# A change to a kernel

A Trainium2 kernel in raw Bass. Each change is traced through the code before it is run; then its result is given, and at the end why.

## The inputs

From the reference program:

~~~python
D_MODEL = 1024
BATCH = 1
SEQ = 1024
DEPTH = 1
DEC_BATCH = 8
DEC_SEQ = 4
PAST_LEN = 4096
PAGE_SIZE = 128
C_CONV = D_MODEL
CONV_WIDTH = 31
N_HEADS = 8
QK_NOPE = 128
QK_ROPE = 64
V_DIM = 128
Q_LORA = 384
KV_LORA = 256
ROPE_THETA = 10000.0
Q_BLOCK = 128
ATTN_SCALE = (QK_NOPE + QK_ROPE) ** -0.5
D_FF = 2816
FFN_CONV_WIDTH = 3
DN_ALPHA = (2.0 * DEPTH) ** 0.25
DN_BETA = (8.0 * DEPTH) ** -0.25
LN_EPS = 1e-5
RMS_EPS = 1e-6
SPLIT_Q = 2 * C_CONV
SPLIT_KV = SPLIT_Q + Q_LORA
SPLIT_KR = SPLIT_KV + KV_LORA
SPLIT_GATE = SPLIT_KR + QK_ROPE
IN_WIDTH = SPLIT_GATE + 2 * D_MODEL
POOL_NUM, POOL_DEN = 5, 4
kernel_name = 'hybrid_conformer_mla_convffn_deepnorm_step'
~~~

The reference program's inputs, by name, type and shape:

~~~text
x_prompt: float32 [1, 1024, 1024]
x_sample: float32 [8, 4, 1024]
cache_kv_latent: float32 [1, 320, 128, 256]
cache_k_rope: float32 [1, 320, 128, 64]
state_conv: float32 [1, 8, 30, 1024]
state_ffn_conv: float32 [1, 8, 2, 5632]
page_table: int32 [8, 32]
w_in: float32 [1, 1024, 4800]
b_in: float32 [1, 4800]
conv_dw_w: float32 [1, 31, 1024]
conv_dw_b: float32 [1, 1024]
conv_ln_g: float32 [1, 1024]
conv_ln_b: float32 [1, 1024]
w_conv_out: float32 [1, 1024, 1024]
q_norm_g: float32 [1, 384]
w_uq: float32 [1, 384, 1536]
kv_norm_g: float32 [1, 256]
w_uk: float32 [1, 256, 8, 128]
w_uv: float32 [1, 256, 8, 128]
w_mla_out: float32 [1, 1024, 1024]
w_mix_out: float32 [1, 1024, 1024]
ln1_g: float32 [1, 1024]
ln1_b: float32 [1, 1024]
w_up: float32 [1, 1024, 5632]
ffn_dw_w: float32 [1, 3, 5632]
ffn_dw_b: float32 [1, 5632]
w_down: float32 [1, 2816, 1024]
ln2_g: float32 [1, 1024]
ln2_b: float32 [1, 1024]
~~~

## The kernel

This version passes the check below. Parts that the changes do not touch are left out, as marked.

~~~python
from contextlib import ExitStack
import numpy as np
import concourse.bass as bass
from concourse import mybir
F32 = mybir.dt.float32
F32R = mybir.dt.float32r
BF16 = mybir.dt.bfloat16
I32 = mybir.dt.int32
ALU = mybir.AluOpType
ACT = mybir.ActivationFunctionType
AX = mybir.AxisListType
P = 128
D = 1024
S = 1024
NB, NT = 8, 4
NS = NB * NT
T = S + NS
CW = 31
FW = 3
H = 8
DN, DR, DV = 128, 64, 128
QL, KL = 384, 256
# ... lines 23 to 25 left out
SCALE = (DN + DR) ** -0.5
# ... lines 27 to 30 left out
C_KR = C_KV + KL
C_G = C_KR + DR
NEG = -1.0e30
MT = D // P
CH = T // 3
# ... lines 36 to 39 left out
V_A, V_GL, V_Q, V_KV, V_KR = 0, 8, 16, 19, 21
V_GA, V_GB, V_CB, V_LG, V_LB, V_QG, V_KG, V_FB = 22, 30, 38, 46, 54, 62, 65, 67
# ... lines 42 to 44 left out
def program(nc, A, O):
    ctx = ExitStack()
    with ctx:
        base0 = (nc.sbuf_base + 63) // 64 * 64
        top = nc.sbuf_usable_end
        def at(name, shape, dt, off):
            size = int(np.prod(shape[1:])) * (2 if dt == BF16 else 4)
            assert base0 + off + size <= top, (name, base0 + off + size, top)
            return nc.alloc_sbuf_tensor_at(name, shape, dt, offset=base0 + off)
        def sem(name):
            return ctx.enter_context(nc.semaphore(name))
        ident = at("ident", [P, P], F32, 0)
# ... lines 57 to 65 left out
        R0 = 4480
# ... lines 67 to 73 left out
        N3 = N2 + 2 * H
# ... lines 75 to 92 left out
        Z = R1 + 4 * XB
# ... lines 94 to 109 left out
        ps6 = ctx.enter_context(nc.psum_tensor("ps6", [P, 6, 512], F32))
        psx = [ps6[:, 0:3, :], ps6[:, 3:6, :]]
        pst = ctx.enter_context(nc.psum_tensor("pst", [P, 2, 512], F32))
        def acc(j):
            return psx[j % 2][:, :, 0:CH]
        def dram(name, shape):
            return nc.dram_tensor(name, shape, F32, kind="Internal").ap()
# ... lines 117 to 127 left out
        X0 = R1
# ... lines 129 to 158 left out
        qsr = at("qsr", [P, H, NS], F32, Z + 26112)
        cnr = at("cnr", [NS, KL], F32, Z + 27136)
        mnew = at("mnew", [H * NT, NB, NS], F32, Z + 28160)
        cnT = at("cnT", [P, 2, NS], F32, Z + 29184)
        krT = at("krT", [P, NS], F32, Z + 29440)
# ... lines 164 to 168 left out
        rinv = at("rinv", [P, 8], F32, Z + 29856)
        HT = H * NT
# ... lines 171 to 179 stand in the diff
        qlr = at("qlr", [P, 2, KL], F32, A0 + 40960)
        selb = at("selb", [P, NB, HT], F32, A0 + 40960)
# ... lines 182 to 188 stand in the diff
        lsg = at("lsg", [P, 2, NB], F32, A0 + 50688)
        ltg = at("ltg", [P, NB], F32, A0 + 50752)
        fac = at("fac", [P, NB], F32, A0 + 50816)
        nmb = at("nmb", [NB, HT], F32, A0 + 50880)
        dfb = at("dfb", [NB, 4, HT], F32, A0 + 51008)
        efb = at("efb", [NB, 4, HT], F32, A0 + 51520)
        tfb = at("tfb", [NB, 4, HT], F32, A0 + 52032)
        lfb = at("lfb", [NB, HT], F32, A0 + 52544)
        rfb = at("rfb", [NB, HT], F32, A0 + 52672)
        ffb = at("ffb", [NB, 4, HT], F32, A0 + 52800)
        qall = at("qall", [P, 3, NB, HT], F32, A0 + 55552)
        pn = at("pn", [NS, HT], F32, Z + 31904)
# ... lines 201 to 206 left out
        wuvp = at("wuvp", [P, 2, H * DV], F32, A0 + 16384)
# ... lines 208 to 335 left out
        qr_t = sem("q_rope_terms")
# ... lines 337 to 351 left out
        wuv_in = sem("w_uv_in")
        c_in_q = [[sem(f"cache{j}_in{g}") for g in range(4)] for j in range(2)]
        k_in = [sem(f"cache_rope_in{g}") for g in range(4)]
        ql_t = sem("w_uk_or_sample_down_parts_in_psum")
        ql_r = sem("w_uk_or_sample_down_parts_read")
        ql_p = sem("q_latent_done")
# ... lines 358 to 365 stand in the diff
        nw_done = sem("new_scores_done")
# ... lines 367 to 373 stand in the diff
        cm_v = sem("combine_steps_vector")
        cm_a = sem("combine_steps_scalar")
# ... lines 376 to 462 left out
        w_in_v = A["w_in"].rearrange("l (k p) c -> p (l k) c", p=P)
        w_co_v = A["w_conv_out"].rearrange("l (k p) c -> p (l k) c", p=P)
        def slot3(t, n):
            return t[:, n % t.shape[1], :].rearrange("p (k c) -> p k c", c=P)
        def split(x):
            return x.rearrange("p (c n) -> p c n", n=CH)
# ... lines 469 to 476 stand in the diff
        CV = count("d p q a b v e f " + " ".join(f"u{k} n{k}" for k in range(MT)))
        CS = count(" ".join(f"sq{m}" for m in range(MT)) + " sd br0 br1 br2 " + " ".join(f"x{k}" for k in range(MT)))
# ... lines 479 to 492 left out
        T_ADD0, T_HI0, T_LO0 = (max(x.values()) for x in (VS, AS, GS))
        RR_IN0, F_IN0 = 16 * MT, [48, 32, 32, 32] + 4 * [8 * MT]
# ... lines 495 to 501 stand in the diff
        BN = {str(t): n for t, n in ((0, 2), (1, 4), (8, 6), (2, 8), (3, 10), (4, 15), (5, 16), (6, 17), (7, 18))}
        PA = count(" ".join(f"c11{t}" for t in range(TH)) + " u23 u20 u43 u21 u40 u22 u41 u42 "
                   + " ".join(f"c12{t}" for t in range(TH)) + " u30 u31 c220 u32 c221 u33 c222 c223 "
                   + " ".join(f"c21{t}" for t in range(TH)))
        p_bank = (pst[:, :, :], ps6[:, 0:2, :], ps6[:, 2:4, :], ps6[:, 4:6, :])
# ... lines 507 to 509 left out
        d_bank = ((ps6[:, 2, :], ps6[:, 3, :], ps6[:, 0, :], ps6[:, 1, :]),
                  (pst[:, 0, :], pst[:, 1, :], ps6[:, 4, :], ps6[:, 5, :]))
        d_tile = lambda e, t: d_bank[e % 2][t]
# ... lines 513 to 523 stand in the diff
        def score_block(i):
            n = (i + 1) * P
# ... lines 526 to 532 left out
        def _(sp):
# ... lines 534 to 536 left out
            for t in range(9):
# ... lines 538 to 543 left out
                if t < 8:
                    sp.dma_start(xrow[t % 4][:, :], A["x_prompt"][0, t * P:(t + 1) * P, :]).then_inc(x_in[t % 4], 16)
                else:
                    sp.dma_start(xrow[0][0:NS, :], A["x_sample"].rearrange("b t c -> (b t) c")).then_inc(x_in[0], 16)
                if t == 0:
                    sp.dma_start(ident[:, :], A["c_ident"]).then_inc(c_in, 16)
            row = lambda v: v.rearrange("l (r p) -> (l r) p", p=P)
            rows = [(0, row(A["b_in"][:, 0:C_KR])), (V_GA, row(A["b_in"][:, C_G:])),
# ... lines 552 to 556 left out
            for c, w, f in kr_parts:
                sp.dma_start(vrow[V_KR:V_KR + 1, c:c + w], A["b_in"][:, C_KR + f:C_KR + f + w]).then_inc(v_in, 16)
# ... lines 559 to 564 left out
            sp.dma_start(maskc[:, :], A["c_mask"]).then_inc(c2_in, 16)
            for t in (2, 3):
                load(t, w_in_v[:, :, gate_cols[t]:gate_cols[t] + P])
            sp.dma_start(wrow[:, :], A["w_mix_out"][0, 0:P, :]).then_inc(wr_in, 16)
# ... lines 569 to 580 left out
            for m in range(1, MT):
# ... lines 582 to 590 left out
                sp.dma_start(wrow[:, :], A["w_mix_out"][0, m * P:(m + 1) * P, :]).then_inc(wr_in, 16)
# ... lines 592 to 765 left out
            def y_store(t):
                n = tile_n(t)
                dst = O["y_p"][0, t * P:(t + 1) * P, :] if t < 8 else O["y_s"].rearrange("b t c -> (b t) c")
# ... lines 769 to 836 left out
        def _(act):
            def hi(n):
                act.wait_ge(raw_in[n % RAW], 16 * (n // RAW + 1))
                act.wait_ge(w_used, n + 1)
                nc.scalar.activation(whi[:, n % HL, :], wraw[:, n % RAW, :], ACT.Copy).then_inc(hi_done, 1)
# ... lines 842 to 876 left out
            for m in range(MT):
                s = m % 2
                past = lambda t: 1 if m >= CSUM and t % 2 == 0 else 0
                for t in range(4):
# ... lines 881 to 901 left out
                    elif t == 1:
                        if m == MT - 2:
                            act.wait_ge(ffn_out, TW_OUT)
                        nc.scalar.activation(split(sg[s][:, :]), acc(1), ACT.Sigmoid,
                                             bias=vec[:, m + V_GL:m + V_GL + 1]).then_inc(free[1], 1)
# ... lines 907 to 953 left out
            def swish(m):
# ... lines 955 to 957 left out
                step(f"x{m}", nc.scalar.activation(tmp[m % 2][:, :], u[:, m, :], ACT.Silu, scale=vec[:, V_LG + m:V_LG + m + 1],
                                                   bias=vec[:, V_LB + m:V_LB + m + 1]))
# ... lines 960 to 1083 left out
            def act_second_rope(h):
                act.wait_ge(proj_done, 2 * h + 1)
                for to, p0, n in ((0, DR, DR), (DR, DR + 32, 32), (DR + 32, DR, 32)):
                    ins = nc.scalar.activation(split(qrb[to:to + n, :]), psx[0][p0:p0 + n, :, 0:CH], ACT.Copy, scale=SCALE)
# ... lines 1088 to 1096 left out
            def act_exp_row(h, i):
# ... lines 1098 to 1100 left out
                nc.scalar.activation(prob_block(i, pbuf[i % 3][:, 0:n]), score_block(i), ACT.Exp, bias=nmx[:, i:i + 1],
                                     accum_out=rs[:, i:i + 1]).then_inc(free[i % 2], 1)
# ... lines 1103 to 1120 left out
            def act_head(h, s, more, i2):
# ... lines 1122 to 1153 left out
                else:
# ... lines 1155 to 1157 left out
                    for r in range(4):
                        act.wait_ge(ql_t, r + 1)
                        nc.scalar.activation(wukT[:, 2 * r:2 * r + 2, :, :].rearrange("p h k n -> p (h k n)"),
                                             psx[r // 2][:, r % 2, :], ACT.Copy).then_inc(ql_r, 1)
                act_out(h, 3)
            act.sem_inc(o_read, 2)
# ... lines 1164 to 1169 left out
            with act.Fori(0, H // 2 - 1) as i:
                for s in range(2):
                    act_head(2 * i + s, s, True, i)
# ... lines 1173 to 1228 stand in the diff
            act.wait_ge(cm_p, 3)
            nc.scalar.activation(olr[:, 0, :], psx[1][:, 0, 0:KL], ACT.Copy).then_inc(cm_a, 1)
            values_hi((MT - 1,), slice(EARLY, S))
            act.wait_ge(cm_p, 4)
            nc.scalar.activation(ol[:, 0, :, :].rearrange("p h (b t) -> p b h t", b=NB),
                                 pst[:, 0, 0:NB * HT].rearrange("p (b h t) -> p b h t", h=H, b=NB), ACT.Copy).then_inc(cm_a, 1)
# ... lines 1235 to 1247 left out
            def said(ins, sem_, name, table):
                told[name] = told.get(name, 0) + 1
                assert len(told) == table[name], name
                ins.then_inc(sem_, 1)
            def step(name, ins):
                said(ins, l1_s, name, AS)
            def square(m):
# ... lines 1255 to 1258 left out
                dst = tmp[m % 2] if m else stat
# ... lines 1260 to 1272 left out
            def biased(c, k, dst):
                return nc.scalar.activation(dst[:, k, part3(c)], res[:, k, part3(c)], ACT.Identity,
                                            bias=vec[:, V_L1B + k:V_L1B + k + 1])
# ... lines 1276 to 1308 left out
            def first_tap(q, v):
                f = q + v * FT
                tap, bias = fwv[:, f:f + 1], vec[:, V_FB + f:V_FB + f + 1]
# ... lines 1312 to 1323 left out
                nc.scalar.activation(hb[v][:, S:].rearrange("p (b t) -> p b t", t=NT), se[v][:, :, 0:NT], ACT.Identity,
                                     bias=bias, scale=tap).then_inc(tap_done, 1)
            def small(q, v):
# ... lines 1327 to 1333 left out
                new = ue[v][:, FW - 1 + S:].rearrange("p (b t) -> p b t", t=NT)
# ... lines 1335 to 1395 left out
            def state_rows_out():
# ... lines 1397 to 1400 left out
                for g, n in ((SG - 2, P), (SG - 1, srows(SG - 1)), (SG, 2 * FT * (FW - 1))):
                    ins = nc.scalar.activation(fout[0:n, g, :], p_rows[0:n, 1, (g - 4) * P:(g - 3) * P], ACT.Copy)
# ... lines 1403 to 1496 left out
        def _(pool):
            pool.sem_inc(lo_done, RAW)
            def lo(n):
                pool.wait_ge(hi_done, n + 1)
                nc.gpsimd.tensor_tensor(wlo[:, n % HL, :], wraw[:, n % RAW, :], whi[:, n % HL, :].bitcast(F32),
                                        ALU.subtract).then_inc(lo_done, 1)
# ... lines 1503 to 1518 left out
            def x_tile(k):
# ... lines 1520 to 1526 left out
                if k:
                    first = tmp[0] if k == 1 else stat
                    nc.gpsimd.tensor_tensor(stat[:, :], first[:, :], tmp[k % 2][:, :], ALU.add).then_inc(x_sum, 1)
# ... lines 1530 to 1585 left out
                                            whi[:, n % HL, 0:w].bitcast(F32), ALU.subtract).then_inc(lo_done, 1 + h % 2)
            kv_rows = A["cache_kv_latent"].rearrange("l g (a r) c -> (l g a) (r c)", r=8)
# ... lines 1588 to 1599 stand in the diff
            pool.wait_ge(idx_done, 4)
            pool.wait_ge(w_used, N2 + HL + 2 * H)
            pool.wait_ge(orow_out[0], 32 * 5)
            pool.wait_ge(orow_out[1], 32 * 4)
            for g in range(4):
                gather_rope(0, g)
# ... lines 1606 to 1609 left out
            gather_latent(0, 3)
            for b in range(1, NB):
# ... lines 1612 to 1626 stand in the diff
                if m == 0:
# ... lines 1628 to 1632 left out
            def low(c):
                for k in (1, 3, 5, 7):
                    if k < 4:
# ... lines 1636 to 1638 left out
                        nc.gpsimd.tensor_scalar(res[:, k, part3(c)], res[:, k, part3(c)], vec[:, V_L1B + k:V_L1B + k + 1],
                                                None, ALU.add).then_inc(l1_g, 1)
# ... lines 1641 to 1698 left out
        def _(dve):
# ... lines 1700 to 1712 left out
            with dve.Fori(0, MT // 2) as i:
                for s in range(2):
# ... lines 1715 to 1735 left out
                    rows = gs_ext[s][:, :, :]
# ... lines 1737 to 1740 left out
                    half = [0, 0]
                    for k_ in range(CW):
                        for x in range(2):
# ... lines 1744 to 1748 left out
                            dst = um[:, x * 512:(x + 1) * 512] if k_ == CW - 1 else pst[:, x, :]
# ... lines 1750 to 1752 left out
                        if k_ == 0:
                            after(k)
                            last = link(nc.vector.reduce_sum(um[:, S:], prod[:, :, :, :].rearrange("p b t k -> p (b t) k"),
                                                             axis=AX.X))
# ... lines 1757 to 1903 left out
            def dve_values(h, r):
                dve.wait_ge(proj_hi, 5 * h + (4 + r))
                rows = slice(2 * r, 2 * r + 2)
# ... lines 1907 to 1955 left out
            dve.sem_inc(pt_lo, 2)
# ... lines 1957 to 1964 left out
            for g in range(4):
                nc.vector.tensor_scalar(idx[:, :, g], ptb[:, :], 16.0, part[:, g:g + 1],
                                        ALU.mult, ALU.add).then_inc(idx_done, 1)
            dve_head(H - 2, 0, True, H // 2 - 1)
            dve_head(H - 1, 1, False, H // 2 - 1)
            dve.wait_ge(pv_done, 4 * H + 1)
# ... lines 1971 to 1979 stand in the diff
            dve.wait_ge(ql_p, 1)
            nc.vector.tensor_copy(qlr[:, 1, :], psx[0][:, 1, 0:KL]).then_inc(ql_c, 1)
# ... lines 1982 to 2047 stand in the diff
            maxes, sums = (pst[0:NB, 0, k * P:(k + 1) * P] for k in range(2))
            nc.vector.tensor_reduce(out=nmb[:, :], in_=maxes.rearrange("b (j q) -> b q j", q=HT), axis=AX.X, op=ALU.min
                                    ).then_inc(cm_v, 1)
            dve.wait_ge(cm_v, 2)
            over_groups = lambda x: x[:, :].unsqueeze(1).to_broadcast([NB, 4, HT])
            nc.vector.tensor_tensor(dfb[:, :, :], over_groups(nmb), maxes.rearrange("b (j q) -> b j q", q=HT), ALU.subtract
                                    ).then_inc(cm_v, 1)
            dve.wait_ge(cm_a, 1)
            nc.vector.tensor_tensor(tfb[:, :, :], efb[:, :, :], sums.rearrange("b (j q) -> b j q", q=HT), ALU.mult
                                    ).then_inc(cm_v, 1)
            dve.wait_ge(cm_v, 4)
            nc.vector.reduce_sum(lfb[:, :], tfb[:, :, :].rearrange("b j q -> b q j"), axis=AX.X).then_inc(cm_v, 1)
# ... lines 2060 to 2077 left out
            nc.vector.tensor_copy(olr[:, 1, :], psx[1][:, 1, 0:KL]).then_inc(cm_v, 1)
            dve.wait_ge(cm_p, 4)
            nc.vector.tensor_copy(ol[:, 1, :, :].rearrange("p h (b t) -> p b h t", b=NB),
                                  pst[:, 1, 0:NB * HT].rearrange("p (b h t) -> p b h t", h=H, b=NB)).then_inc(cm_v, 1)
# ... lines 2082 to 2092 left out
            for m in range(MT):
                dve.wait_ge(w_used, N3 + m + HL + 1)
# ... lines 2095 to 2101 left out
                nc.vector.tensor_tensor(mt[m % 2][:, :], mt[m % 2][:, :], stg[m % 2][:, :], ALU.add).then_inc(mg_done, 1)
# ... lines 2103 to 2107 left out
            def step(name, ins):
                told[name] = 1
                assert len(told) == VS[name], name
                ins.then_inc(l1_v, 1)
# ... lines 2112 to 2245 left out
            def a_sum(x):
# ... lines 2247 to 2249 left out
                if e == 2:
                    dve.wait_ge(dn2_in[k % CR], DN2_IN0[k % CR] + 16 * (k // CR + 1))
                    ins = nc.vector.tensor_tensor(kept, raw, a_raw2(k), ALU.add)
                elif e == 3:
                    dve.wait_ge(ml_done, F_LO0 + x - KH + 1)
                    ins = nc.vector.tensor_tensor(kept, kept, raw, ALU.subtract)
                else:
                    dve.wait_ge(l1_v, SUM0 + x - 3 * KH + 1)
                    ins = nc.vector.tensor_tensor(raw, raw, kept, ALU.subtract)
# ... lines 2259 to 2264 left out
            dve.sem_inc(h_chain, 12)
            dve.sem_inc(f_done, 1)
# ... lines 2267 to 2296 left out
            def step(name, ins):
                said[name] = 1
                assert len(said) == YV[name], name
                ins.then_inc(y_v, 1)
            def add(name, out, a, b):
                added[name] = 1
                assert len(added) == PA[name], name
                nc.vector.tensor_tensor(out, a, b, ALU.add).then_inc(p_add, 1)
# ... lines 2305 to 2325 left out
            def second_row_end(t):
                dve.wait_ge(p_add, PA[f"u3{t}"])
                add(f"c22{t}", acc_c[:, t, :], acc_a[:, t, :], acc_c[:, t, :])
            def second_row(t):
                dve.wait_ge(y_t, 6 * TH + t + 1)
                dve.wait_ge(p_add, PA[f"c22{t}"])
                add(f"c21{t}", acc_a[:, t, :], d_tile(6, t), acc_a[:, t, :])
            def y_part(t, h):
                return halves_of(t)[h] if t < 8 else d_tile(4, h)[0:NS, :]
            def y_out_of(t, h):
                return halves_of(t)[h] if t < 8 else yrow[0:NS, h * NH:(h + 1) * NH]
# ... lines 2337 to 2343 stand in the diff
                    dve.wait_ge(p_add, PA[f"c2{h + 1}{t - TH}"])
                return nc.vector.bn_stats(bst[t][0:n, h, :], y_part(t, h))
# ... lines 2346 to 2351 left out
            def normalise(t):
# ... lines 2353 to 2358 left out
                for h in (1, 0):
                    ins = nc.vector.scalar_tensor_tensor(out=y_out_of(t, h), in0=y_part(t, h), scalar=mv[t][0:n, 0:1],
# ... lines 2361 to 2369 left out
            for x in range(2, NX):
# ... lines 2371 to 2379 left out
                if x == 20:
                    nc.vector.reduce_sum(spick[:, :], ident[:, :].rearrange("p (r q) -> p q r", q=NS), axis=AX.X).then_inc(ql_c, 1)
# ... lines 2382 to 2407 left out
        def _(pe):
# ... lines 2409 to 2725 left out
            pe.sem_inc(t_done, 3)
            pe.sem_inc(pv_done, 1)
# ... lines 2728 to 2740 left out
            pe.wait_ge(ql_r, 4)
# ... lines 2742 to 2744 left out
            for half in range(2):
                for x in range(4):
                    h = 4 * half + x
                    last = nc.tensor.matmul(psx[0][x * NS:(x + 1) * NS, half, 0:KL], qsn[:, h, :],
                                            wukT[:, h, :, :].rearrange("p k n -> p (k n)"), start=True, stop=True)
            last.then_inc(ql_p, 1)
            pe.wait_ge(ql_r, 5)
            pe.wait_ge(ql_c, 3)
            for half in range(2):
# ... lines 2754 to 2865 stand in the diff
                    for w in (whi, wlo):
                        nc.tensor.matmul(psx[0][:, c, 0:CH], slot3(w, N3)[:, k, :], vth[:, k, part3(c)],
                                         start=k == 0 and w is whi, stop=False)
            def mla_lo(cs_, ks):
                for k in ks:
                    pe.wait_ge(vl_done, max(MT // 2 + 1 if 2 in cs_ else 0, k + (1 if k < MT // 2 else 2)))
                    for c in cs_:
                        last = nc.tensor.matmul(psx[0][:, c, 0:CH], slot3(whi, N3)[:, k, :], vtl[:, k, part3(c)],
# ... lines 2874 to 2885 stand in the diff
            pe.wait_ge(cm_v, 9)
            pe.wait_ge(or_done, NB)
            for half in range(2):
                for x in range(4):
                    b = 4 * half + x
                    last = nc.tensor.matmul(psx[1][x * HT:(x + 1) * HT, half, 0:KL], selb[:, b, :], orw[:, b, :],
# ... lines 2892 to 2901 left out
            pe.wait_ge(wuv_in, 16)
# ... lines 2903 to 2925 left out
            def step(name, ins):
                told[name] = 1
                assert len(told) == PS[name], name
                ins.then_inc(l1_p, 1)
# ... lines 2930 to 3157 left out
    new = np.full((NS, NB, H, NT), NEG, np.float32)
# ... lines 3159 to 3165 left out
def kernel(**inputs):
# ... lines 3167 to 3169 left out
    arrays, ins, outs = {}, {}, {}
# ... lines 3171 to 3175 left out
        ins[name] = nc.dram_tensor(f"in_{name}", a.shape, mybir.dt.from_np(a.dtype), kind="ExternalInput").ap()
    for name, shape in _OUTS:
        outs[name] = nc.dram_tensor(f"out_{name}", shape, F32, kind="ExternalOutput").ap()
# ... lines 3179 to 3181 left out
~~~

## The check

Each version is built for the chip and then run in the instruction-level simulator with its race detector on. The run must end, and the outputs must be finite and agree with the reference within bounds. A version can fail by a data race, a semaphore race, a deadlock, NaN or inf, wrong values, a read of memory that it has not written, or a refusal by the build. The simulator fills memory that was never written with NaN and refuses most reads of bytes that still belong to an earlier tile.

## Change 1, to the kernel above

~~~diff
--- before.py
+++ after.py
@@ -171,9 +171,11 @@
         NTL = PAST // P
         cb = [at(f"cb{j}", [P, NTL, KL], F32, X0 + j * 32768) for j in range(2)]
         A0 = U0 + XB
-        ctb = [at(f"ct{g}", [P, 2, 512], F32, (R0 + 8192 + g * 4096, R0 + 16384 + g * 4096, A0 - 16384 + g * 4096)[g // 2 if g < 4 else 2])
-               for g in range(8)]
-        kt = [at(f"kt{p}", [P, 2, 2, P], F32, A0 + 16384 + p * 2048) for p in range(4)]
+        QD, LB, RB = 32, KL // 32, DR // 32
+        ctb = [at(f"ct{g}", [P, LB, NTL // 4, QD], F32, (R0 + 8192, R0 + 24576, A0, A0 + 8192)[g]) for g in range(4)]
+        ctr = at("ctr", [P, RB, NTL, QD], F32, A0 + 16384)
+        qrl = [at(f"qrl{x}", [P, NB, LB // 2, HT], F32, (R0 + 20480, R0 + 36864)[x]) for x in range(2)]
+        qrr = at("qrr", [P, NB, RB, HT], F32, X0 + 65536)
         kb = at("kb", [P, NTL, DR], F32, A0 + 32768)
         orw = at("orw", [P, NB, KL], F32, A0 + 24576)
         px = at("px", [P, 8, P], F32, A0 + 40960)
@@ -182,7 +184,6 @@
         olr = at("olr", [P, 2, KL], F32, A0 + 41984)
         vsr = at("vsr", [P, 2, DV], F32, A0 + 40960)
         ex = at("ex", [P, 2 * 512 + NS], F32, A0 + 45056)
-        qc = [at(f"qc{j}", [P, 4, HT], F32, A0 + 49408 + j * 512) for j in range(2)]
         sn = at("sn", [P, NS], F32, A0 + 50432)
         mxc = at("mxc", [P, 2], F32, A0 + 50560)
         nmg = at("nmg", [P, NB], F32, A0 + 50624)
@@ -358,8 +359,6 @@
         ql_c = sem("q_latent_read")
         qc_done = sem("sample_queries_set")
         ct_done = sem("cache_transposed")
-        ct_a = sem("cache_copied_by_scalar")
-        ct_v = sem("cache_copied_by_vector")
         sc_done = sem("sample_scores_done")
         mf_done = sem("sample_max_done")
         ex_done = sem("sample_exp_done")
@@ -367,7 +366,6 @@
         nw_read = sem("new_scores_read")
         spt_done = sem("sample_prob_transposed")
         spt_a = sem("sample_prob_copied_by_scalar")
-        spt_v = sem("sample_prob_copied_by_vector")
         spv_done = sem("sample_pv_steps")
         or_done = sem("sample_out_copied")
         cm_p = sem("combine_steps_tensor")
@@ -469,8 +467,6 @@
         gate_cols = (0, D, C_G + D, C_G)
         PVB = (0, 1, 1, 0)
         kr_parts = ((0, 64, 0), (64, 32, 32), (96, 32, 0))
-        def place(j, u):
-            return psx[(j + u) % 2]
         def count(names):
             return {name: k + 1 for k, name in enumerate(names.split())}
         STEPS = 5 + 2 * CW + 3
@@ -495,7 +491,7 @@
         S3_0, SUM0, RS0, RD0 = T_ADD0 + 8, T_ADD0 + 8 + KH, T_HI0 + 8, T_LO0 + 4
         RS = {n: RS0 + j + 1 for j, n in enumerate(("11", "22", "samples", "12", "21"))}
         TW_IN, TW_C, TW_OUT = 32 * KH, 4 * KH, 16 * KH
-        UP_V0, UP_A0, F_HI0, F_LO0, SP_T0, SP_C0 = MT, MT, 2 * MT + 1, MT, 4, 6
+        UP_V0, UP_A0, F_HI0, F_LO0, SP_T0, SP_C0 = MT, MT, 2 * MT + 1, MT, 4, 12
         part3 = lambda c: slice(c * CH, (c + 1) * CH)
         Y_TURN = (0, 1, 8, 2, 3, 4, 5, 6, 7)
         YV = count(" ".join(f"s{t} a{t} r{t} b{t}0 b{t}1" for t in Y_TURN))
@@ -513,11 +509,17 @@
         d_parts = lambda e: d_bank[(e + 1) % 2][TH - 1]
         halves_of = lambda t: ((acc_b[:, t, :], acc_d[:, t, :]) if t < TH else
                                (acc_a[:, t - TH, :], acc_c[:, t - TH, :]))
-        TURN = [g + (g >= 4) for g in range(8)]
-        A_CHUNK, A_PAIR, A_ALL = (1, 3, 4, 5, 6, 8, 9, 11), {0: 2, 2: 7, 3: 10}, 11
-        V_CHUNK, V_PAIR, V_ALL = (1, 2, 3, 5, 6, 7, 8, 9), {1: 4}, 9
+        S4 = ps6[:, 1:5, 0:NTL // 4 * QD]
+        NEW = ps6[:, 0, :]
+        Q_SETS = 6
         W = psx[1][:, 2, :]
         EARLY = 2 * CH
+        def set_in_psum(x):
+            return (ps6[:, 2 + x // 2, x % 2 * 256:(x % 2 + 1) * 256] if x < LB else ps6[:, 0, (x - LB) * 256:(x - LB + 1) * 256]
+                    ).rearrange("p (h b t) -> p b h t", h=H, b=NB)
+        def query_set(x):
+            return (qrl[x // (LB // 2)][:, :, x % (LB // 2), :] if x < LB else qrr[:, :, x - LB, :]
+                    ).rearrange("p b (h t) -> p b h t", h=H)
         def key_parts(i):
             n = (i + 1) * P
             return [(0, n)] if n <= 512 else [(0, n // 2), (n // 2, n)] if i == 4 else [(0, 512), (512, n)]
@@ -1173,56 +1175,48 @@
             act_head(H - 2, 0, True, H // 2 - 1)
             act_head(H - 1, 1, False, H // 2 - 1)
             act.wait_ge(pv_done, 4 * H + 1)
-            def chunk_a(b, j, g):
-                act.wait_ge(ct_done, 8 * b + (g + 1))
-                nc.scalar.activation(ctb[g][:, 0, :], place(j, TURN[g])[:, 0, :], ACT.Copy).then_inc(ct_a, 1)
-                if g // 2 in A_PAIR and g % 2 == 0:
-                    nc.scalar.activation(kt[g // 2][:, :, :, :].rearrange("p c w n -> p (c w n)"), psx[0][:, 2, :], ACT.Copy
-                                         ).then_inc(ct_a, 1)
             def act_exp(b):
                 act.wait_ge(mf_done, 3 * b + 3)
+                if b:
+                    act.wait_ge(spt_done, b)
+                by_slot = lambda x: x.rearrange("p (t i k) -> p i t k", i=4, k=QD)
+                nc.scalar.activation(by_slot(ex[:, 0:1024]), S4.rearrange("p i (t k) -> p i t k", k=QD), ACT.Exp,
+                                     bias=nmg[:, b:b + 1], accum_out=lsg[:, 0, b:b + 1])
+                nc.scalar.activation(ex[:, 1024:], sn[:, :], ACT.Exp, bias=nmg[:, b:b + 1],
+                                     accum_out=lsg[:, 1, b:b + 1]).then_inc(ex_done, 1)
+            def prob_copies(b, turned, new):
                 act.wait_ge(spt_done, b + 1)
-                nc.scalar.activation(ex[:, 0:1024], pst[:, :, :].rearrange("p r n -> p (r n)"), ACT.Exp,
-                                     bias=nmg[:, bass.ds(b, 1)],
-                                     accum_out=lsg[:, 0, bass.ds(b, 1)])
-                nc.scalar.activation(ex[:, 1024:], sn[:, :], ACT.Exp, bias=nmg[:, bass.ds(b, 1)],
-                                     accum_out=lsg[:, 1, bass.ds(b, 1)]).then_inc(ex_done, 1)
-            def prob_a(b, turned):
-                act.wait_ge(spt_done, b + 2)
-                nc.scalar.activation(px[:, 0:4, :].rearrange("p t q -> p (t q)"), turned[:, 0, :], ACT.Copy
-                                     ).then_inc(spt_a, 1)
+                if b:
+                    act.wait_ge(spv_done, b)
+                for x in range(2):
+                    ins = nc.scalar.activation(px[:, 4 * x:4 * x + 4, :].rearrange("p t q -> p (t q)"), turned[:, x, :], ACT.Copy)
+                    if x == 0:
+                        ins.then_inc(spt_a, 1)
+                nc.scalar.activation(pn[:, :], new[0:NS, P:P + HT], ACT.Copy).then_inc(spt_a, 1)
             def values_hi(ks, cols):
                 for k in ks:
                     nc.scalar.activation(vth[:, k, cols], vt[:, k, cols], ACT.Copy).then_inc(vh_done, 1)
-            def act_sample(b, j, first=False, last=False):
-                chunk_a(b, j, 0)
-                chunk_a(b, j, 1)
-                if not first:
-                    act_exp(b - 1)
-                chunk_a(b, j, 2)
-                chunk_a(b, j, 3)
-                if not first:
-                    prob_a(b - 1, place(j, 4))
-                for g in range(4, 8):
-                    chunk_a(b, j, g)
-                    if last and g in (4, 7):
-                        act.wait_ge(spv_done, 2 * (NB - 1))
-                        values_hi(range(g - 4, g) if g == 4 else range(4, MT), slice(0, EARLY))
             act.wait_ge(ql_p, 1)
             nc.scalar.activation(qlr[:, 0, :], psx[0][:, 0, 0:KL], ACT.Copy).then_inc(ql_r, 1)
             act.wait_ge(ql_p, 2)
             nc.scalar.activation(qall[:, 1, :, :].rearrange("p b (h t) -> p b h t", h=H),
                                  pst[:, 1, 0:H * NS].rearrange("p (h b t) -> p b h t", h=H, b=NB), ACT.Copy).then_inc(ql_r, 1)
-            act_sample(0, 0, True)
-            hi(N3)
-            hi(N3 + 1)
-            with act.Fori(0, NB // 2 - 1) as i:
-                act_sample(2 * i + 1, 1)
-                act_sample(2 * i + 2, 0)
-            act_sample(NB - 1, 1, last=True)
-            act_exp(NB - 1)
-            act.dma_start(wuvp[:, :, :], A["w_uv"][0].rearrange("(k p) h n -> p k (h n)", p=P)).then_inc(wuv_in, 16)
-            prob_a(NB - 1, psx[1])
+            act.wait_ge(ql_p, 3)
+            for x in range(LB // 2):
+                nc.scalar.activation(query_set(x), set_in_psum(x), ACT.Copy).then_inc(ql_r, 1)
+            for x in range(RB):
+                nc.scalar.activation(query_set(LB + x), set_in_psum(LB + x), ACT.Copy).then_inc(ql_r, 1)
+            for b in range(NB):
+                act_exp(b)
+                if b == NB - 1:
+                    act.dma_start(wuvp[:, :, :], A["w_uv"][0].rearrange("(k p) h n -> p k (h n)", p=P)).then_inc(wuv_in, 16)
+                    hi(N3 + 1)
+                prob_copies(b, *((pst, NEW) if b < NB - 1 else (psx[1], pst[:, 1, :])))
+                if b == 0:
+                    hi(N3)
+                if b == NB - 2:
+                    act.wait_ge(spv_done, NB - 1)
+                    values_hi(range(MT), slice(0, EARLY))
             act.wait_ge(cm_v, 3)
             nc.scalar.activation(efb[:, :, :], dfb[:, :, :], ACT.Exp).then_inc(cm_a, 1)
             values_hi(range(MT - 1), slice(EARLY, S))
@@ -1588,12 +1582,12 @@
             kr_rows = A["cache_k_rope"].rearrange("l g (a r) c -> (l g a) (r c)", r=8)
             def gather_rope(b, g):
                 if b:
-                    pool.wait_ge(ct_done, 8 * (b - 1) + 2 * g + 1)
+                    pool.wait_ge(ct_done, 5 * (b - 1) + 1)
                 pool.indirect_dma_start(kb[:, 8 * g:8 * g + 8, :].rearrange("p t c -> p (t c)"), None, kr_rows,
                                         bass.IndirectOffsetOnAxis(ap=idx[:, b, g:g + 1], axis=0)).then_inc(k_in[g], 16)
             def gather_latent(b, g):
                 if b >= 2:
-                    pool.wait_ge(spv_done, 2 * (b - 2) + 1 + g // 2)
+                    pool.wait_ge(spv_done, b - 1)
                 pool.indirect_dma_start(cb[b % 2][:, 8 * g:8 * g + 8, :].rearrange("p t c -> p (t c)"), None, kv_rows,
                                         bass.IndirectOffsetOnAxis(ap=idx[:, b, g:g + 1], axis=0)
                                         ).then_inc(c_in_q[b % 2][g], 16)
@@ -1612,15 +1606,14 @@
                 if b == 1:
                     for g in range(4):
                         gather_latent(b, g)
-                for g in range(3):
+                for g in range(4):
                     gather_rope(b, g)
                 if b > 1:
                     for g in range(4):
                         gather_latent(b, g)
-                gather_rope(b, 3)
                 if b == 2:
                     lo(N3)
-                    lo(N3 + 1)
+            lo(N3 + 1)
             for n in range(N3 + 2, N5 + 2):
                 lo(n)
                 m = n - N4 - 1
@@ -1971,9 +1964,6 @@
             hbt = lambda x: x.rearrange("p (h b t) -> p b h t", h=H, b=NB)
             nc.vector.tensor_copy(qall[:, 2, :, :].rearrange("p b (h t) -> p b h t", h=H),
                                   hbt(qsr[:, :, :].rearrange("p h n -> p (h n)"))).then_inc(ql_c, 1)
-            for j in range(2):
-                nc.vector.memset(qc[j][DR:P, 2, :], 0.0).then_inc(qc_done, 1)
-                nc.vector.memset(qc[j][0:DR, 3, :], 0.0).then_inc(qc_done, 1)
             nc.vector.memset(krT[DR:P, :], 0.0).then_inc(qc_done, 1)
             nc.vector.memset(sn[:, :], NEG).then_inc(qc_done, 1)
             nc.vector.reduce_sum(sel[:, :], ident[:, :].rearrange("p (r q) -> p q r", q=HT), axis=AX.X).then_inc(ql_c, 1)
@@ -1982,66 +1972,43 @@
             dve.wait_ge(ql_p, 2)
             nc.vector.tensor_copy(qall[:, 0, :, :].rearrange("p b (h t) -> p b h t", h=H),
                                   hbt(pst[:, 0, 0:H * NS])).then_inc(ql_c, 1)
-            def queries(b, j):
-                at_b = lambda x: x.rearrange("p o n -> p (o n)")
-                nc.vector.tensor_copy(qc[j][:, 0:2, :], qall[:, 0:2, bass.ds(b, 1), :].rearrange("p k o n -> p k (o n)")
-                                      ).then_inc(qc_done, 1)
-                nc.vector.tensor_copy(qc[j][0:DR, 2, :], at_b(qall[0:DR, 2, bass.ds(b, 1), :])).then_inc(qc_done, 1)
-                nc.vector.tensor_copy(qc[j][DR:P, 3, :], at_b(qall[DR:P, 2, bass.ds(b, 1), :])).then_inc(qc_done, 1)
-            def chunk_v(b, j, g):
-                dve.wait_ge(ct_done, 8 * b + (g + 1))
-                nc.vector.tensor_copy(ctb[g][:, 1, :], place(j, TURN[g])[:, 1, :]).then_inc(ct_v, 1)
-                if g // 2 in V_PAIR and g % 2 == 0:
-                    nc.vector.tensor_copy(kt[g // 2][:, :, :, :].rearrange("p c w n -> p (c w n)"), psx[0][:, 2, :]
-                                          ).then_inc(ct_v, 1)
-            def new_scores(b, first):
+            def turn_rope(b):
+                if b:
+                    dve.wait_ge(sc_done, b)
+                for g in range(4):
+                    dve.wait_ge(k_in[g], 16 * (b + 1))
+                nc.vector.transpose(ctr[:, :, :, :], kb[:, :, :].rearrange("p t (j k) -> p j t k", k=QD)).then_inc(ct_done, 1)
+            def turn_latent(b, g):
+                dve.wait_ge(c_in_q[b % 2][g], 16 * (b // 2 + 1))
+                nc.vector.transpose(ctb[g][:, :, :, :], cb[b % 2][:, 8 * g:8 * g + 8, :].rearrange("p t (j k) -> p j t k", k=QD)
+                                    ).then_inc(ct_done, 1)
+            def new_scores(b):
                 dve.wait_ge(nw_done, b + 1)
-                if not first:
+                if b:
                     dve.wait_ge(ex_done, b)
-                nc.vector.tensor_tensor(sn[0:HT, :], W[0:HT, 256:256 + NS],
-                                        mnew[:, bass.ds(b, 1), :].rearrange("p o n -> p (o n)"), ALU.add).then_inc(nw_read, 1)
+                nc.vector.tensor_tensor(sn[0:HT, :], NEW[0:HT, 0:NS], mnew[:, b, :], ALU.add).then_inc(nw_read, 1)
                 dve.wait_ge(nw_read, b + 1)
                 nc.vector.reduce_max(mxc[:, 1:2], sn[:, :], axis=AX.X).then_inc(mf_done, 1)
             def group_max(b):
-                dve.wait_ge(sc_done, 2 * b + 2)
-                nc.vector.reduce_max(mxc[:, 0:1], pst[:, :, :].rearrange("p r n -> p (r n)"), axis=AX.X).then_inc(mf_done, 1)
+                dve.wait_ge(sc_done, b + 1)
+                nc.vector.reduce_max(mxc[:, 0:1], S4, axis=AX.XY).then_inc(mf_done, 1)
                 dve.wait_ge(mf_done, 3 * b + 2)
-                nc.vector.reduce_max(nmg[:, bass.ds(b, 1)], mxc[:, :], axis=AX.X, negate=True).then_inc(mf_done, 1)
-            def prob_v(b, turned):
-                dve.wait_ge(spt_done, b + 2)
-                nc.vector.tensor_copy(px[:, 4:8, :].rearrange("p t q -> p (t q)"), turned[:, 1, :])
-                nc.vector.tensor_copy(pn[:, :], W[0:NS, 288:288 + HT]).then_inc(spt_v, 1)
+                nc.vector.reduce_max(nmg[:, b:b + 1], mxc[:, :], axis=AX.X, negate=True).then_inc(mf_done, 1)
             def out_copy(b):
-                dve.wait_ge(spv_done, 2 * b + 2)
-                nc.vector.tensor_copy(orw[:, bass.ds(b, 1), :].rearrange("p o n -> p (o n)"), W[:, 0:KL]).then_inc(or_done, 1)
-            def dve_sample(b, j, first=False, last=False):
-                chunk_v(b, j, 0)
-                if not first:
-                    group_max(b - 1)
-                for g in range(1, 4):
-                    chunk_v(b, j, g)
-                if not first:
-                    prob_v(b - 1, place(j, 4))
-                chunk_v(b, j, 4)
-                if not first:
+                dve.wait_ge(spv_done, b + 1)
+                nc.vector.tensor_copy(orw[:, b, :], W[:, 0:KL]).then_inc(or_done, 1)
+            dve.wait_ge(ql_p, 3)
+            for x in range(LB // 2, LB):
+                nc.vector.tensor_copy(query_set(x), set_in_psum(x)).then_inc(qc_done, 1)
+            for b in range(NB):
+                turn_rope(b)
+                for g in range(3):
+                    turn_latent(b, g)
+                new_scores(b)
+                if b:
                     out_copy(b - 1)
-                chunk_v(b, j, 5)
-                chunk_v(b, j, 6)
-                new_scores(b, first)
-                chunk_v(b, j, 7)
-                if not last:
-                    queries(b + 1, 1 - j)
-            dve.wait_ge(ql_c, 4)
-            dve.wait_ge(ql_r, 6)
-            dve.wait_ge(qc_done, 6)
-            queries(0, 0)
-            dve_sample(0, 0, first=True)
-            with dve.Fori(0, NB // 2 - 1) as i:
-                dve_sample(2 * i + 1, 1)
-                dve_sample(2 * i + 2, 0)
-            dve_sample(NB - 1, 1, last=True)
-            group_max(NB - 1)
-            prob_v(NB - 1, psx[1])
+                turn_latent(b, 3)
+                group_max(b)
             dve.wait_ge(ex_done, NB)
             nc.vector.tensor_tensor(ltg[:, :], lsg[:, 0, :], lsg[:, 1, :], ALU.add).then_inc(cm_v, 1)
             dve.wait_ge(cm_p, 1)
@@ -2337,7 +2304,7 @@
             def half_stats(t, h):
                 n = tile_n(t)
                 if t == 8:
-                    dve.wait_ge(ql_p, 2 + h + 1)
+                    dve.wait_ge(ql_p, 3 + h + 1)
                 elif t < TH:
                     dve.wait_ge(p_add, PA[f"c1{h + 1}{t}"])
                 else:
@@ -2754,112 +2721,70 @@
                 for k in range(2):
                     last = nc.tensor.transpose(pst[:, k, half * P:(half + 1) * P], qlr[:, half, k * P:(k + 1) * P], ident[:, :])
             last.then_inc(ql_p, 1)
+            for x in range(LB):
+                for half in range(2):
+                    c = x % 2 * 256 + half * P
+                    for i in range(4):
+                        nc.tensor.matmul(ps6[i * QD:(i + 1) * QD, 2 + x // 2, c:c + P], qlr[:, half, x * QD:(x + 1) * QD],
+                                         ident[:, :], start=True, stop=True)
+            pe.wait_ge(qr_t, 3 * H)
+            for x in range(RB):
+                for i in range(4):
+                    last = nc.tensor.matmul(ps6[i * QD:(i + 1) * QD, 0, x * 256:(x + 1) * 256], ident[:, x * QD:(x + 1) * QD],
+                                            qsr[:, :, :].rearrange("p h n -> p (h n)"), start=True, stop=True)
+            last.then_inc(ql_p, 1)
             pe.wait_ge(ql_c, 4)
-            pe.wait_ge(ql_r, 6)
-            def head(b, j, first):
-                if not first:
-                    pe.wait_ge(or_done, b)
-                dst = W[0:HT, 256:256 + NS]
+            pe.wait_ge(ql_r, 12)
+            pe.wait_ge(qc_done, Q_SETS)
+            def head(b):
+                if b:
+                    pe.wait_ge(spt_a, 2 * b)
+                dst = NEW[0:HT, 0:NS]
                 for k in range(2):
-                    nc.tensor.matmul(dst, qc[j][:, k, :], cnT[:, k, :], start=k == 0, stop=False)
-                nc.tensor.matmul(dst, qc[j][:, 2, :], krT[:, :], start=False, stop=True).then_inc(nw_done, 1)
-            def turn(b, j, g, first, half):
-                if g % 2 == 0:
-                    pe.wait_ge(c_in_q[j][g // 2], 16 * half + 16)
-                    pe.wait_ge(k_in[g // 2], 16 * b + 16)
-                if g == 5:
-                    if not first:
-                        pe.wait_ge(spt_a, b)
-                        pe.wait_ge(spt_v, b)
-                elif g >= 2:
-                    before = {2: 0, 3: 1, 4: 3, 6: 4, 7: 5}[g]
-                    pe.wait_ge(ct_a, A_ALL * b + A_CHUNK[before])
-                    pe.wait_ge(ct_v, V_ALL * b + V_CHUNK[before])
-                elif not first:
-                    pe.wait_ge(ct_a, A_ALL * b + (A_CHUNK[6 + g] - A_ALL))
-                    pe.wait_ge(ct_v, V_ALL * b + (V_CHUNK[6 + g] - V_ALL))
-                dst = place(j, TURN[g])
-                for v in range(4):
-                    for k in range(2):
-                        last = nc.tensor.transpose(dst[:, k, v * P:(v + 1) * P], cb[j][:, 4 * g + v, k * P:(k + 1) * P],
-                                                   ident[:, :])
-                if g % 2 == 0:
-                    pair = g // 2
-                    if pair == 2:
-                        pe.wait_ge(ct_v, V_ALL * b + V_PAIR[1])
-                    elif pair:
-                        pe.wait_ge(ct_a, A_ALL * b + A_PAIR[pair - 1])
-                    elif not first:
-                        pe.wait_ge(ct_a, A_ALL * b + (A_PAIR[3] - A_ALL))
-                    for v in range(4):
-                        t = 8 * pair + 2 * v
-                        last = nc.tensor.transpose(psx[0][:, 2, v * P:(v + 1) * P],
-                                                   kb[:, t:t + 2, :].rearrange("p t c -> p (t c)"), ident[:, :])
-                last.then_inc(ct_done, 1)
-            def scores(b, j, r, first=False):
-                if r == 0:
-                    pe.wait_ge(ct_a, A_ALL * b + A_CHUNK[3])
-                    pe.wait_ge(ct_v, V_ALL * b + V_CHUNK[3])
-                    pe.wait_ge(qc_done, 3 * b + 9)
-                    if not first:
-                        pe.wait_ge(ex_done, b)
-                else:
-                    pe.wait_ge(ct_a, A_ALL * b + A_ALL)
-                    pe.wait_ge(ct_v, V_ALL * b + V_ALL)
-                for step in range(4):
-                    for x in range(4):
-                        g = 4 * r + x
-                        out = pst[x * HT:(x + 1) * HT, r, :]
-                        if step < 2:
-                            nc.tensor.matmul(out, qc[j][:, step, :], ctb[g][:, step, :], start=step == 0, stop=False)
-                        else:
-                            out = out.rearrange("q (w e n) -> q e w n", w=2, e=2)[:, step - 2, :, :]
-                            last = nc.tensor.matmul(out, qc[j][:, step, :], kt[g // 2][:, g % 2, :, :], start=False,
-                                                    stop=step == 3)
+                    nc.tensor.matmul(dst, qall[:, k, b, :], cnT[:, k, :], start=k == 0, stop=False)
+                nc.tensor.matmul(dst, qall[:, 2, b, :], krT[:, :], start=False, stop=True).then_inc(nw_done, 1)
+            def scores(b):
+                for step, x in enumerate((*range(LB, LB + RB), *range(LB))):
+                    if step == 0:
+                        pe.wait_ge(ct_done, 5 * b + 1)
+                    if step == RB:
+                        pe.wait_ge(ct_done, 5 * b + 5)
+                    for g in range(4):
+                        for i in range(4):
+                            rows = slice(i * QD, (i + 1) * QD)
+                            if x < LB:
+                                w, keys = qrl[x // (LB // 2)][rows, b, x % (LB // 2), :], ctb[g][rows, x, :, :]
+                            else:
+                                w, keys = qrr[rows, b, x - LB, :], ctr[rows, x - LB, 8 * g:8 * g + 8, :]
+                            last = nc.tensor.matmul(S4[g * HT:(g + 1) * HT, i, :], w, keys.rearrange("p t k -> p (t k)"),
+                                                    start=step == 0, stop=step == LB + RB - 1)
                 last.then_inc(sc_done, 1)
-            def prob_turn(b, turned):
+            def prob_turn(b, turned, new):
                 pe.wait_ge(ex_done, b + 1)
+                pe.wait_ge(nw_read, b + 1)
+                if b:
+                    pe.wait_ge(spt_a, 2 * b)
                 for t in range(8):
                     nc.tensor.transpose(turned[:, t // 4, (t % 4) * P:(t % 4 + 1) * P], ex[:, t * P:(t + 1) * P],
                                         ident[:, :])
-                nc.tensor.transpose(W[0:NS, 288:288 + P], ex[:, 1024:], ident[:, :]).then_inc(spt_done, 1)
-            def values(b, j):
-                pe.wait_ge(spt_a, b + 1)
-                pe.wait_ge(spt_v, b + 1)
+                nc.tensor.transpose(new[0:NS, P:2 * P], ex[:, 1024:], ident[:, :]).then_inc(spt_done, 1)
+            def values(b):
+                pe.wait_ge(spt_a, 2 * b + 1)
+                if b:
+                    pe.wait_ge(or_done, b)
                 for t in range(8):
-                    for x in range(4):
-                        last = nc.tensor.matmul(W[x * HT:(x + 1) * HT, 0:KL], px[:, t, x * HT:(x + 1) * HT],
-                                                cb[j][:, 16 * (t // 4) + 4 * x + t % 4, :], start=t == 0,
-                                                stop=t == 7 and x > 0)
-                    if t == 3:
-                        last.then_inc(spv_done, 1)
+                    if t == 4:
+                        pe.wait_ge(spt_a, 2 * b + 2)
+                    for g in range(4):
+                        nc.tensor.matmul(W[g * HT:(g + 1) * HT, 0:KL], px[:, t, g * HT:(g + 1) * HT], cb[b % 2][:, 8 * g + t, :],
+                                         start=t == 0, stop=t == 7 and g > 0)
                 nc.tensor.matmul(W[0:HT, 0:KL], pn[:, :], cnr[:, :], start=False, stop=True).then_inc(spv_done, 1)
-            def pe_sample(b, j, half, first=False):
-                turn(b, j, 0, first, half)
-                if not first:
-                    scores(b - 1, 1 - j, 1)
-                turn(b, j, 1, first, half)
-                turn(b, j, 2, first, half)
-                turn(b, j, 3, first, half)
-                if not first:
-                    pe.wait_ge(ct_a, A_ALL * b + A_CHUNK[2])
-                    pe.wait_ge(ct_v, V_ALL * b + V_CHUNK[2])
-                    prob_turn(b - 1, place(j, 4))
-                turn(b, j, 4, first, half)
-                if not first:
-                    values(b - 1, 1 - j)
-                scores(b, j, 0, first)
-                turn(b, j, 5, first, half)
-                turn(b, j, 6, first, half)
-                head(b, j, first)
-                turn(b, j, 7, first, half)
-            pe.sem_inc(spt_done, 1)
-            pe_sample(0, 0, 0, first=True)
-            for i in range(0, NB // 2 - 1):
-                pe_sample(2 * i + 1, 1, i)
-                pe_sample(2 * i + 2, 0, i + 1)
-            pe_sample(NB - 1, 1, NB // 2 - 1)
-            scores(NB - 1, 1, 1)
+            for b in range(NB):
+                if b:
+                    prob_turn(b - 1, pst, NEW)
+                    values(b - 1)
+                head(b)
+                scores(b)
             def mla_hi(c, ks):
                 for k in ks:
                     pe.wait_ge(vh_done, 2 * MT + 1 if c == 2 else k + 1)
@@ -2874,12 +2799,13 @@
                                                 start=False, stop=k == KT - 1)
                 return last
             pe.wait_ge(lo_done, N3 + RAW + 1)
+            pe.wait_ge(nw_read, NB)
             mla_hi(0, range(KT))
-            prob_turn(NB - 1, psx[1])
+            prob_turn(NB - 1, psx[1], pst[:, 1, :])
             pe.wait_ge(cm_v, 1)
             nc.tensor.transpose(pst[0:NB, 0, 0:P], nmg[:, :], ident[:, :])
             nc.tensor.transpose(pst[0:NB, 0, P:2 * P], ltg[:, :], ident[:, :]).then_inc(cm_p, 1)
-            values(NB - 1, 1)
+            values(NB - 1)
             pe.wait_ge(cm_v, 7)
             nc.tensor.transpose(pst[:, 1, 0:NB], ffb[:, :, :].rearrange("b j q -> b (j q)"), ident[0:NB, 0:NB]).then_inc(cm_p, 1)
             mla_hi(1, range(0, 3))
~~~

### Trace

1. The hunks, in order.
   - Buffers: `ctb` becomes 4 tiles, `kt` is replaced by `ctr`, `qrl`/`qrr` are added, `qc` is removed.
   - Semaphores `ct_a`, `ct_v`, `spt_v` and helper `place` go; `SP_C0` goes 6 to 12.
   - `S4` = ps6 banks 1-4, `NEW` = bank 0, `W` stays bank 5, `Q_SETS` = 6.
   - ACT: new `act_exp`, `prob_copies`, query copies, later `hi(N3+1)`.
   - Pool: new waits on `ct_done` and `spv_done`; `lo(N3+1)` after the gathers.
   - DVE: 32x32 transposes, new maxima, four query copies; `half_stats` waits one more `ql_p`.
   - PE: query replication, row-tiled scores, a new tail.

2. SBUF spans. `ctb[g]` is 8*8*32*4 = 8192 B: R0+8192..16384, R0+24576..32768, A0..A0+16384, exactly the old eight tiles' bytes. `ctr` is 2*32*32*4 = 8192 B, A0+16384..24576, the old `kt` bytes, and ends where `orw` starts. `qrl` is 4096 B each, at R0+20480 and R0+36864. `qrr` is 2048 B at X0+65536, directly after `cb[1]`. The capacity does not grow, as these lie inside existing regions.

3. Does `qrl` share bytes with the weight rings? Their allocations are left out. The moved `hi(N3 + 1)` and `lo(N3 + 1)` suggest ring slots. `hi(N3 + 1)` now follows `act_exp(7)`, which waits `mf_done` 24, hence `sc_done` 8: the last read of `qrl` is over. `lo(N3+1)` waits `hi_done`. The initial writes to `qrl` follow `ql_p` 3, which completes after all earlier PE reads. `hi(N3)` writes another slot under that reading. Closed on printed lines, except the unseen layout.

4. Query replication. For x=0..7, output is ps6 bank 2+x//2, partitions 32i..32i+31, columns `x % 2 * 256 + half * P`. `qlr[:, half, ...]` has K=128, M=32, and identity moving: column = 128*half + 32*(h%4) + n = 32h+n, matching `(h b t)`. Every matmul has `start=True` and none accumulates, so cleared bits harm nothing. The rope sets take `ident[:, x*32...]` against `qsr`, giving rows 32x..32x+31 in bank 0. The old code used rows 0:DR of the same tile for the even slot, so these are the rope features.

5. Are these banks still being read? PE waits `ql_r` 5 and `ql_c` 3 beforehand. The former covers both the `wukT` copies and ACT's bank-0 read; the latter is DVE's third increment: `qall` 2, `sel`, and the bank-1 `qlr` copy. Both engines have finished their heads. The added `qr_t` wait of 3*H has its increments left out.

6. Counts. `ql_r`: 4+1+1+4+2 = 12, matching the PE wait and `SP_C0`. `qc_done`: krT, sn, then four copies = 6 = `Q_SETS`. `ql_p` is 3 before the later phase, matching `3 + h + 1`. `ql_c` remains 4 at the end of the set-up. ACT reads banks 2, 3, 0; DVE reads 4, 5; no shared bank.

7. DVE transposes. Input `p j t k` with k=32 yields `ctb[g][32i+d, j, t, k] = cb[32i+k, 8g+t, 32j+d]`. The Trainium skill's Vector page gives independent 32x32 blocks, which is the layout needed. Source and destination are SBUF fp32. Whether the builder accepts three free dimensions is not stated by the Trainium skill; the total and innermost run are multiples of 32.

8. Scores. Operands use partitions 32i..32i+31 on both sides; output is partitions 32g, bank 1+i, 256 columns. Could different row tiles meet in one bank? The PSUM page's collision concerns different row tiles in one bank; here row tile i writes only bank 1+i. Each (g,i) gets `start` at step 0 and `stop` at step 9; the sum spans 2 rope and 8 latent chunks.

9. Dropped zero halves of `qc`. `head` uses `qall[:, 2, b, :]` with `krT`; `memset(krT[DR:P, :], 0.0)` zeroes the lower keys, and PE's `qc_done` 6 orders it. The `qall` rows are all written. Equivalent.

10. Key order. S4 column 32t+k in bank i is slot 8g+t, partition 32i+k. `by_slot` places it at 128t+32i+k. The transposed `px[:, t, 32g..]` then meets `cb[b % 2][:, 8 * g + t, :]`. The old 16/4 grouping is replaced consistently. New probabilities are `new[0:NS, P:P+HT]`, group 0, added to `W[0:HT]`, which gets `stop` only there.

11. Trip b=0: `turn_rope` waits `k_in` 16, ct_done 1; latents bring 2..4. `head(0)` waits spt_a 0, giving nw_done 1; `new_scores` gives mf_done 1. Latent 3 gives ct_done 5; `scores` waits 1 then 5, sc_done 1; mf_done 2, 3; `act_exp` gives ex_done 1. `prob_turn(0)` waits ex_done 1 and nw_read 1, spt_done 1; ACT copies, spt_a 1, 2; `values(0)`, spv_done 1.

12. Trip b=3: `turn_rope` waits sc_done 3, protecting `ctr` and every `ctb`. `prob_turn(2)` waits ex_done 3 and spt_a 4; `values(2)` waits 5, or_done 2, then 6. `head(3)` waits spt_a 6, so ACT's bank-0 read is over. `scores(3)` waits ct_done 16, 20; ex_done 3 already freed S4. DVE's `out_copy(2)` waits spv_done 3, which PE produces before `head(3)`.

13. Does removing the initial `spt_done` increment shift anything? `prob_copies(b)` waits b+1, `act_exp(b)` waits b to reuse `ex`. Correct. Only the third copy carries the second `spt_a`; ScalarE is strict FIFO by the PSUM page, and PE waits for 2b+2 before t=4.

14. Pool. `gather_rope(b)` waits 5(b-1)+1, the transpose that emptied `kb`. `gather_latent(b)` waits spv_done b-1, after `values(b-2)`, which itself follows `scores(b-2)` and its transposes. `lo(N3)` needs `hi(N3)`, issued after `prob_copies(0)`; that needs no later gather. No cycle.

15. Tail. At b=6 ACT waits spv_done 7; `values(6)` needs spt_a 14 and or_done 6, both available. `values_hi` then runs. PE after `scores(7)` waits lo_done and nw_read 8; bank 0 is free since `head(7)` waited spt_a 14. `prob_turn(7)` uses banks 3, 4 and pst bank 1 after ex_done 8. The `nmg` transposes use pst bank 0, while ACT reads pst bank 1. The later bank-1 transpose follows `values(7)`, which waited spt_a 16. `wuvp` overwrites `ctr` after `act_exp(7)`, hence after scores.

16. Is `qrr` safe? Later overwriters and its earlier contents are in left-out lines. Its writes follow `ql_p` 3, but not the pool's `orow_out` waits; where the output rows lie is unseen. Unseen SP waits on sample semaphores also cannot be checked. Neither gives a printed fault.

17. Maxima: `axis=AX.XY` reduces S4's two free dimensions. `mxc[:, 1:2]` is rewritten after ex_done b, and `mf_done` 3b+2 orders both halves. The printed lines show no fault. The riskiest new access is `qrl`/`qrr` over reused space; for `qrl` it is closed by `act_exp`'s `mf_done` wait before `hi(N3 + 1)`. A pass is expected.

Verdict before the run: it passes the check (chance of passing: 75 in 100).

### Result

The version passed the check. It also gave the right result on a Trainium2 chip.

## Why change 1 passed

A near version failed with a data race:

~~~text
PsumBankConflict: PSUM bank conflict (core 0): Activation READ(ps6) and the earlier DVE READ(ps6) both use PSUM bank 0, partitions 0-31, and nothing orders them: the earlier instruction is DVE instruction #979 and engine Activation is only synchronized with DVE instructions through #973.
Prior Instruction I-7169 : DVE TensorCopy out=[dt.float32@qrr_151_set+32:[[512, 128], [64, 8], [1, 32]]] in=[dt.float32@ps6_set+256:[[3072, 128], [4, 8], [32, 8], [1, 4]]]  update:S[sample_queries_set]++1
[cut]
~~~

From that version to this one (the hunks that bear on the fault; 8 others are left out):

~~~diff
--- before.py
+++ after.py
@@ -492,5 +492,5 @@
         RS = {n: RS0 + j + 1 for j, n in enumerate(("11", "22", "samples", "12", "21"))}
         TW_IN, TW_C, TW_OUT = 32 * KH, 4 * KH, 16 * KH
-        UP_V0, UP_A0, F_HI0, F_LO0, SP_T0, SP_C0 = MT, MT, 2 * MT + 1, MT, 4, 11
+        UP_V0, UP_A0, F_HI0, F_LO0, SP_T0, SP_C0 = MT, MT, 2 * MT + 1, MT, 4, 12
         part3 = lambda c: slice(c * CH, (c + 1) * CH)
         Y_TURN = (0, 1, 8, 2, 3, 4, 5, 6, 7)
@@ -511,5 +511,6 @@
                                (acc_a[:, t - TH, :], acc_c[:, t - TH, :]))
         S4 = ps6[:, 1:5, 0:NTL // 4 * QD]
-        Q_SETS = 7
+        NEW = ps6[:, 0, :]
+        Q_SETS = 6
         W = psx[1][:, 2, :]
         EARLY = 2 * CH
@@ -1204,5 +1205,6 @@
             for x in range(LB // 2):
                 nc.scalar.activation(query_set(x), set_in_psum(x), ACT.Copy).then_inc(ql_r, 1)
-            nc.scalar.activation(query_set(LB), set_in_psum(LB), ACT.Copy).then_inc(ql_r, 1)
+            for x in range(RB):
+                nc.scalar.activation(query_set(LB + x), set_in_psum(LB + x), ACT.Copy).then_inc(ql_r, 1)
             for b in range(NB):
                 act_exp(b)
@@ -1999,5 +2001,4 @@
             for x in range(LB // 2, LB):
                 nc.vector.tensor_copy(query_set(x), set_in_psum(x)).then_inc(qc_done, 1)
-            nc.vector.tensor_copy(query_set(LB + 1), set_in_psum(LB + 1)).then_inc(qc_done, 1)
             for b in range(NB):
                 turn_rope(b)
@@ -2734,10 +2735,10 @@
             last.then_inc(ql_p, 1)
             pe.wait_ge(ql_c, 4)
-            pe.wait_ge(ql_r, 11)
+            pe.wait_ge(ql_r, 12)
             pe.wait_ge(qc_done, Q_SETS)
             def head(b):
                 if b:
-                    pe.wait_ge(nw_read, b)
-                dst = W[0:HT, 256:256 + NS]
+                    pe.wait_ge(spt_a, 2 * b)
+                dst = NEW[0:HT, 0:NS]
                 for k in range(2):
                     nc.tensor.matmul(dst, qall[:, k, b, :], cnT[:, k, :], start=k == 0, stop=False)
~~~

The easiest place to break is the hand-over of the ten replicated query sets from PSUM. `set_in_psum` puts sets 0 to 7 in ps6 banks 2 to 5, two per bank, and both rope sets in bank 0. ACT and DVE start copying on the same `wait_ge(ql_p, 3)`, and nothing orders them against each other. The split must therefore follow banks. ACT takes sets 0 to 3 (banks 2, 3) and, by `for x in range(RB):`, both rope sets (bank 0); DVE takes sets 4 to 7 (banks 4, 5).

The near version gave `set_in_psum(LB)` to ACT and `set_in_psum(LB + 1)` to DVE. The message names that DVE copy: output at `qrr` offset 32, input at `ps6` offset 256, against an Activation read of bank 0. The Activation instruction is not printed; it is likely the `LB` copy. Disjoint columns do not help. The PSUM page gives the deciding rule: two engines on one bank and quadrant collide, reads against reads included, and the message applies it.

The moved copy also moves the counts: `ql_r` 4+1+1+4+2 = 12, `Q_SETS` and `qc_done` 2+4 = 6, `SP_C0` 12. `NEW` and its waits also move the new-token scores out of `W`'s bank 5 into bank 0; no run shows what that prevents.

The trace in hindsight. The forecast was right. Step 6 decided it: ACT on banks 2, 3, 0 and DVE on 4, 5, "no shared bank", with counts that recompute. Steps 12 and 15 soundly close the reuse of bank 0 and of pst.

Step 9 is false in "zeroes the lower keys": `krT[DR:P, :]` is feature rows 64 to 127, for all keys. Step 11's "`head(0)` waits spt_a 0" names a wait that the code skips: `if b:` leaves it out at b=0, with no effect on the result.

Step 3's "another slot" and step 2's "inside existing regions" rest on left-out lines or a guess. The pass settles for this check step 7's doubt about the transpose's dimensions and step 16's doubt about `qrr`; the chip gave the right result too.

To carry over. When PSUM results are divided between ScalarE and VectorE copies released by the same semaphore value, list the bank each copy reads and keep any bank and quadrant with one engine unless a wait orders the two; disjoint columns and read-only access do not suffice.
